# A change to a kernel

A Trainium2 kernel in raw Bass. Each change is traced through the code before it is run; then its result is given, and at the end why.

## The inputs

From the reference program:

~~~python
D_MODEL = 1024
BATCH = 1
SEQ = 256
DEPTH = 2
N_META = 16
BLOCK = 128
PAD = BLOCK - N_META
MLA_HEADS = 8
MLA_NOPE = 64
MLA_ROPE = 32
MLA_QK = MLA_NOPE + MLA_ROPE
MLA_V = 64
Q_LORA = 384
KV_LORA = 256
ROPE_BASE = 10000.0
FOX_HEADS = 8
FOX_DIM = 64
CONV_WIDTH = 3
D_FF = 4 * D_MODEL
EPS = 1e-6
NEG = -1e30
N_EVEN = (DEPTH + 1) // 2
N_ODD = DEPTH // 2
ATTN_SPLITS = (Q_LORA, KV_LORA, MLA_ROPE, FOX_HEADS * FOX_DIM, FOX_HEADS * FOX_DIM, FOX_HEADS * FOX_DIM, FOX_HEADS)
ATTN_IN = Q_LORA + KV_LORA + MLA_ROPE + 3 * FOX_HEADS * FOX_DIM + FOX_HEADS
MIX_OUT = MLA_HEADS * MLA_V + FOX_HEADS * FOX_DIM
N_MIXERS = 2
N_ATTN_LAYERS = (DEPTH + 1) // 2
N_MLSTM_LAYERS = DEPTH // 2
DA_HEADS = 8
DA_HEAD_DIM = 64
DA_V_DIM = 2 * DA_HEAD_DIM
DA_PROJ = 3 * DA_HEADS * 2 * DA_HEAD_DIM
Q_BLOCK = 128
REL_BUCKETS = 32
REL_MAX_DIST = 128
ML_HEADS = 4
ML_V_DIM = D_MODEL // ML_HEADS
ML_QK_DIM = ML_V_DIM // 2
ML_CHUNK = 64
CONV_WIDTH_2 = 4
D_FF_2 = 4 * D_MODEL
def setup_inputs(seed=0):
    out = dict(first_inputs(seed))
    for name, value in second_inputs(seed + 1).items():
        if name != "x":
            out[name + "_2"] = value
    return out
def setup_inputs(seed=0):
    import zlib
    import numpy as np
    out = dict(_drawn_inputs(seed))
    spreads = {}
    factors = {'g_mix': 3.331,
     'g_mlp': 3.057,
     'g_cq': 8.0,
     'g_ckv': 8.0,
     'g_q_mla': 8.0,
     'g_k_mla': 8.0,
     'g_q_fox': 8.0,
     'g_k_fox': 8.0,
     'b_forget': 64.0,
     'attn_lambda_q1_2': 200.0,
     'attn_lambda_k1_2': 3.395,
     'attn_lambda_q2_2': 23.208,
     'mlstm_norm_2': 13.216,
     'mlstm_b_i_2': 200.0,
     'mlstm_conv_b_2': 200.0,
     'mlstm_head_norm_2': 128.321,
     'rel_bias_2': 4.664,
     'attn_norm_2': 8.0,
     'attn_lambda_k2_2': 8.0,
     'attn_subln_2': 8.0,
     'mlp_norm_2': 8.0,
     'mlstm_conv_w_2': 4.613}
    for name, (base, spread) in spreads.items():
        noise = np.random.default_rng([zlib.crc32(name.encode()), seed]).standard_normal(out[name].shape)
        drawn = base * np.exp(spread * noise) if base else spread * noise
        out[name] = __import__('jax').numpy.asarray(drawn.astype(out[name].dtype))
    for name, factor in factors.items():
        out[name] = (out[name] * factor).astype(out[name].dtype)
    return out
~~~

## The kernel

This version passes the check below. Parts that the changes do not touch are left out, as marked.

~~~python
from contextlib import ExitStack
import concourse.bass as bass
from concourse import mybir
F32 = mybir.dt.float32
F32R = mybir.dt.float32r
ALU = mybir.AluOpType
ACT = mybir.ActivationFunctionType
P = 128
D = 1024
KB = D // P
N_META, SEQ = 16, 256
T = N_META + SEQ
HALO = N_META - 2
# ... lines 14 to 21 left out
HEADS = 8
NOPE, ROPE, QK, DV = 64, 32, 96, 64
Q_LORA, KV_LORA = 384, 256
CQB, CKVB = Q_LORA // P, KV_LORA // P
FOX = 64
# ... lines 27 to 29 left out
S = SEQ
TS = S // P
BUCKETS = 32
# ... lines 33 to 37 left out
RING = 4
# ... lines 39 to 50 left out
def shape_constants():
# ... lines 52 to 60 left out
    onehot = np.zeros((BUCKETS + 1, 3 * P), f)
# ... lines 62 to 107 left out
VEC_B = [("attn_norm_2", 8, P), ("attn_subln_2", 1, P), ("mlstm_norm_2", 8, P), ("mlstm_conv_w_2", 32, P),
         ("mlstm_conv_b_2", 8, P), ("mlstm_head_norm_2", 8, P), ("mlp_norm_2", 16, P), ("final_norm_2", 8, P),
         ("mlstm_b_i_2", 1, ML_HEADS), ("mlstm_b_f_2", 1, ML_HEADS)]
def rows_of(vecs):
    at, n = {}, 0
    for name, r, _ in vecs:
        at[name] = n
        n += r
    return at, n
def build(nc, d, out):
    blocks, base = plan()
    n_blocks = len(blocks)
    B = {k: v[0] for k, v in base.items()}
    G = {k: v[1] for k, v in base.items()}
    last_block = {}
    for b, (_, g, _) in enumerate(blocks):
# ... lines 124 to 132 left out
    row_b, nb = rows_of(VEC_B)
    FULL, HALOED, LAST = (0, T), (HALO, T - HALO), (N_META, S)
# ... lines 135 to 140 left out
    with ExitStack() as ctx:
        D_KEYS = 6
        HALF, O_ACT = D // 2, 384
        def sb(name, shape, dt=F32, at=ctx):
            return at.enter_context(nc.sbuf_tensor(name, shape, dt))
        def sem(name):
            return ctx.enter_context(nc.semaphore(name))
        PS = ctx.enter_context(nc.psum_tensor("PS", [P, 8, 512], F32))
        raw = [sb(f"raw{i}", [P, 2 * D]) for i in range(RAW)]
        whi = [sb(f"whi{i}", [P, D], F32R) for i in range(RING)]
        wlo = [sb(f"wlo{i}", [P, D], F32R) for i in range(RING)]
        h = sb("h", [P, KB * T])
        x2, y2 = sb("x2", [P, KB * 2 * T], F32R), sb("y2", [P, KB * 2 * T], F32R)
        xh, xl, yh, yl = (x2, 0), (x2, T), (y2, 0), (y2, T)
        ident, ones = sb("ident", [P, P]), sb("ones", [P, P])
        vrow_a, vrow_b = sb("vrow_a", [na, P]), sb("vrow_b", [nb, P])
        vec_a, vec_b = sb("vec_a", [P, na]), sb("vec_b", [P, nb])
        eps = sb("eps", [P, 2])
        lnv, rstd, rstd2 = sb("lnv", [P, T]), sb("rstd", [P, T]), sb("rstd2", [P, T])
# ... lines 160 to 165 stand in the diff
        rel_many = nc.dram_tensor("rel_many", (P, HEADS * 3 * P), F32, kind="Internal").ap()
        with ExitStack() as s:
            hid2 = sb("hid2", [P, FB * 2 * (T - HALO)], F32R, s)
            hh, hl = (hid2, 0), (hid2, 1)
            h_tok, o_gain, o_sq = sb("h_tok", [P, TS, D], F32, s), sb("o_gain", [P, D], F32, s), sb("o_sq", [P, HALF], F32, s)
            o_tok, o_out = h[:, 0:TS * D].rearrange("p (a d) -> p a d", a=TS), h_tok
            o_sums, o_st = sb("o_sums", [P, TS, 2], F32, s), sb("o_st", [P, 6, TS], F32, s)
        N_Z = 8
# ... lines 174 to 180 stand in the diff
            az = sb("az", [P, N_Z, NT * TQ], F32, s)
            asq, ars = sb("asq", [P, 4, T], F32, s), sb("ars", [P, 4, T], F32, s)
            c2 = sb("c2", [P, (CQB + CKVB) * 2 * T], F32R, s)
            ch, cl = (c2, 0), (c2, T)
            vtok, otok = sb("vtok", [TQ, NT, 2 * HEADS * DV], F32, s), sb("otok", [TQ, 2, NT, P], F32, s)
# ... lines 186 to 206 left out
        with ExitStack() as s:
            mz = sb("mz", [P, 2 * KB * S], F32, s)
            mqk, mt1 = sb("mqk", [P, KB * S], F32, s), sb("mt1", [P, KB * S], F32, s)
            mvt = sb("mvt", [P, TS, D], F32, s)
# ... lines 211 to 213 left out
            m_cut = sb("m_cut", [P, S], F32, s)
            m_e, m_p = sb("m_e", [P, 2, TS, S], F32, s), sb("m_p", [P, 2, TS, S], F32, s)
# ... lines 216 to 222 stand in the diff
            hsq_ready hss hln hrs hnorm vt_t vt_ev
            a_s a_max a_exp a_t a_pt a_o a_half a_on a_ot cc_w0 cc_acc cc_y
            d_rt d_rtok d_zero d_hi d_lo d_s d_max d_exp d_ratio d_first d_prob d_t d_pt d_o d_osq d_ss d_ln d_rs d_res lam_dot lam_exp lam_done
            ms_done mg_zero m_scaled mq_first mq_conv mq_conv_odd mq_odd_step mq_log mq_arg mq_exp mq_done ms_log ms_arg mg_abs mg_ln mg_rows mg_t mg_u
            m_arg m_w m_causal m_s m_pr m_nd m_abs m_dmax m_rden m_hn m_hsq m_ss m_ln m_rs m_out""".split()
        Z = {n: sem(n) for n in names}
        w_hi, w_lo, w_used, psum_read = Z["w_hi"], Z["w_lo"], Z["w_used"], Z["psum_read"]
# ... lines 230 to 265 left out
        def at(buf, n, tok):
            if isinstance(buf, tuple):
                return buf[0][:, bass.ds(n * (2 * T) + (buf[1] + tok[0]), tok[1])]
            return buf[:, bass.ds(n * T + tok[0], tok[1])]
# ... lines 270 to 287 left out
        def gain(n, k):
            which, col = GAIN[n]
            return (vec_a if which == "a" else vec_b)[:, bass.ds(k + col, 1)]
        def va(name, k=0, lo=0, hi=P):
            return vec_a[lo:hi, row_a[name] + k:row_a[name] + k + 1]
        def vb(name, k=0, lo=0, hi=P):
            return vec_b[lo:hi, row_b[name] + k:row_b[name] + k + 1]
        def f32(ap):
            return ap.bitcast(F32)
        def kpn(w):
            return w.rearrange("(k p) n -> p k n", p=P)
        def bank(stage, o):
            if stage == "d_in":
# ... lines 301 to 311 stand in the diff
        QK_AT = (0, 2, 3, 1, 7, 9, 8, 10)
        QK_POOL = (2, 4, 7)
# ... lines 314 to 319 left out
        S_AT = (11, 14, 17, 20)
        D_AT = (13, 16, 19, 22)
# ... lines 322 to 328 stand in the diff
        LATENT = {13: 4, 15: 2, 16: 3, 17: 0, 18: 1}
        LATENT_SQ = (act_r[:, 0, :], act_r[:, 1, :], act_s[:, 0, :], act_s[:, 1, :], tmp[:, 0, :])
# ... lines 331 to 369 left out
        def _(sp):
            def load(g, src, i=0, width=2 * P, kbs=KB):
                if g >= RAW:
                    sp.wait_ge(w_lo, i + (last_block[g - RAW] + 1))
                dst = raw[g % RAW][:, 0:kbs * width].rearrange("p (k c) -> p k c", k=kbs)
                sp.dma_start(dst, src).then_inc(raw_ready[g % RAW], 16)
# ... lines 376 to 378 left out
            def mlp(m):
                with sp.Fori(0, FB // 8) as i:
                    for jj in range(4):
                        load(G[f"up{m}"] + jj, kpn(UPW[m])[:, :, bass.ds(i * D + jj * 2 * P, 2 * P)], i * 8)
                if m == 3:
                    for g in range(16):
                        rows = slice(g % 8 * HALF, (g % 8 + 1) * HALF)
                        load(G["dn3"] + g, kpn(DNW[m][rows, :])[:, :, o_cols(g // 8)], width=4 * P, kbs=4)
                    return
                with sp.Fori(0, 2) as i:
                    for jj in range(8):
                        ng, kc = jj // 4, jj % 4
# ... lines 391 to 400 stand in the diff
            load(G["a_flog"], kpn(wa)[:, :, COL_FLOG:COL_FLOG + HEADS], width=HEADS)
            linear("a_rest", wa, [fv, fq + half, fk + half, fv + half, 4 * P, 2 * P, 0])
# ... lines 403 to 423 left out
            for a in range(TS):
                sp.wait_ge(Z["out_right"], a + 1)
                sp.dma_start(out[0, a * P:(a + 1) * P, O_ACT:D], o_out[:, a, O_ACT:D]).then_inc(Z["out_sent"], 16)
            sp.wait_ge(Z["out_sent"], 2 * 16 * TS)
        @block.scalar
        def _(act):
            A = nc.scalar.activation
            def split_hi(b, i=0, per=8):
                if b >= n_blocks:
                    return
                g = blocks[b][1]
                act.wait_ge(raw_ready[g % RAW], i * (16 * (per // 2 // RAW)) + 16 * (g // RAW + 1))
                if b >= RING:
                    act.wait_ge(w_used, i * per + (b - RING + 1))
                A(part_view(whi, b), raw_view(b), ACT.Copy).then_inc(w_hi, 1)
            def split_hi_half(b, half):
                if half == 0:
                    g = blocks[b][1]
                    act.wait_ge(raw_ready[g % RAW], 16 * (g // RAW + 1))
                    act.wait_ge(w_used, b - RING + 1)
                ins = A(half_view(part_view(whi, b), half), half_view(raw_view(b), half), ACT.Copy)
                if half:
                    ins.then_inc(w_hi, 1)
            def rms(idx, dst, width, count, done, upto):
                act.wait_ge(Z["norm_mm"], idx + 1)
                A(lnv[:, 0:count], PS[:, MISC, 0:count], ACT.Ln, bias=eps[:, 0:1], scale=1.0 / width).then_inc(Z["norm_ln"], 1)
                act.wait_ge(Z["norm_ln"], idx + 1)
                A(dst[:, 0:count], lnv[:, 0:count], ACT.Exp, scale=-0.5).then_inc(done, 1)
# ... lines 452 to 457 left out
            def square(n, k, tok):
                act.wait_ge(Z["acc_ready"], 9 * n + k)
                A(sq[:, k % 2, 0:tok[1]], at(h, k, tok), ACT.Square).then_inc(Z["sq_ready"], 1)
            def residual(n, k, tok, ready, i=0, squared=True):
                kk = i * 4 + k
                act.wait_ge(ready[0], i * 4 + ready[1])
                hold(i)
                A(at(xh, kk, tok), at(h, kk, tok), ACT.Copy, scale=gain(n, kk)).then_inc(Z["x_hi"], 1)
                if not squared:
                    return
                if 9 * n + k > 1:
                    act.wait_ge(Z["acc_ready"], i * 4 + (9 * n + k))
                    hold(i)
                A(sq[:, k % 2, 0:tok[1]], at(h, kk, tok), ACT.Square).then_inc(Z["sq_ready"], 1)
# ... lines 472 to 477 left out
            def mlp(m, tok):
                up, dn, c0 = f"up{m}", f"dn{m}", FB * m
                def up_blocks(i):
                    for j in range(8):
                        if m:
# ... lines 483 to 485 left out
                            A(act_r[:, j % 2, 0:S], tmp[:, j % 2, 0:S], ACT.Relu).then_inc(Z["relu_done"], 1)
                            act.wait_ge(Z["relu_done"], i * 8 + (c0 - FB + j + 1))
                        else:
                            act.wait_ge(w_used, i * 8 + (B[up] + j + 1))
                            act.wait_ge(Z["hid_sq"], i * 8 + (c0 + j + 1))
                            A(act_r[:, j % 2, 0:tok[1]], PS[:, bank(up, j), 0:tok[1]], ACT.Relu).then_inc(psum_read, 1)
                            act.wait_ge(psum_read, i * 8 + (O[up] + j + 1))
                            split_hi(B[up] + j + RING + (8 * i if isinstance(i, int) else 0), 0 if isinstance(i, int) else i, 8)
                        A(hid(hh, i * 8 + j, tok[1]), act_r[:, j % 2, 0:tok[1]], ACT.Square).then_inc(Z["hid_hi"], 1)
# ... lines 495 to 506 left out
                with act.Fori(0, 2) as i:
                    for j in range(16):
                        if j < 15:
                            split_hi(B[dn] + j + RING, i, 16)
                        if j % 8 >= 6:
                            o = 2 * (j // 8) + j % 8 - 6
                            residual(2 * m + 2, o, tok, (Z["h_ready"], 8 * m + o + 1), i)
                    split_hi(B[dn] + 15 + RING, i, 16)
            def out_square(c, a):
                act.wait_ge(Z["out_y"], TS * c + a + 1)
                if 2 * c + a:
                    act.wait_ge(Z["out_sq"], TS * c + a)
# ... lines 519 to 537 stand in the diff
            act.dma_start(rope[QK:P, :], d["c_sin"]).then_inc(Z["mask_in"], 16)
            norm(0, FULL)
            def fox_square(u):
# ... lines 541 to 543 left out
                A(asq[:, u % 4, :], a_z(z_in(FOX_J[u]))[:, 0:T], ACT.Square).then_inc(Z["hsq_ready"], 1)
            def mla_square(v):
                rows = QK if v % 4 < 2 else NOPE
                if v % 2:
                    act.wait_ge(w_used, B["a_uq0"] + v // 2 + 1)
                else:
                    act.wait_ge(Z["a_half"], v // 2 + 1)
                A(asq[0:rows, v % 4, :], PS[0:rows, a_bank(O["a_uk"] + v), 0:T], ACT.Square).then_inc(Z["hsq_ready"], 1)
            def head_rstd(u):
# ... lines 553 to 556 left out
                A(ars[:, u % 4, :], PS[:, MISC, 0:T], ACT.Ln, bias=eps[:, 0:1] if fox else 0.0,
                  scale=1.0 / FOX if fox else 1.0 / QK).then_inc(Z["hln"], 1)
                act.wait_ge(Z["hln"], u + 1)
                A(ars[:, u % 4, :], ars[:, u % 4, :], ACT.Exp, scale=-0.5).then_inc(Z["hrs"], 1)
# ... lines 561 to 564 left out
            def a_exp(n):
# ... lines 566 to 569 left out
                A(a_e[0:rows, n % 3, 0:w], a_sm[0:rows, n % 2, 0:w], ACT.Exp, bias=a_st[0:rows, 1, n:n + 1], scale=-1.0,
                  accum_out=a_st[0:rows, 2, n:n + 1]).then_inc(Z["a_exp"], 1)
            for j in range(A_LEAD):
                if 6 <= j:
                    head_rstd(j - 6)
# ... lines 575 to 581 stand in the diff
                    a_values((j - 8) // 2)
                if j == 5:
                    act.wait_ge(Z["fg_abs"], 1)
                    A(fgate[:, 2, :], fgate[:, 1, :], ACT.Exp, scale=-1.0).then_inc(Z["fg_ln"], 1)
# ... lines 586 to 592 left out
            for n in range(-1, N_A + 3):
# ... lines 594 to 598 left out
                if n >= 8 and (n - 8) % (2 * NT) == 0:
                    p = (n - 8) // (2 * NT)
                    act.wait_ge(Z["a_ot"], p + 1)
                    A(at(yh, (p + 4) % 8, FULL), PS[:, SIDE, 0:T], ACT.Copy).then_inc(Z["y_hi"], 1)
# ... lines 603 to 610 left out
                if 2 <= n <= 12 and n % 2 == 0:
                    act.wait_ge(psum_read, j + 1)
                    if j in LATENT:
# ... lines 614 to 619 stand in the diff
                if n == 10:
                    act.wait_ge(Z["c_row"], 2)
                    A(lnv[:, :], rstd2[:, :], ACT.Ln).then_inc(Z["c_ln"], 1)
                    act.wait_ge(Z["c_ln"], 1)
                    A(lnv[:, :], lnv[:, :], ACT.Exp, scale=-0.5).then_inc(Z["c_ln"], 1)
                if 0 <= n - 16 < N_MLA:
                    head_rstd(HEADS + n - 16)
            for q in range(KB):
                residual(1, q, HALOED, (psum_read, O["a_om"] + q + 1), squared=q < 4)
# ... lines 629 to 635 left out
            act.wait_ge(Z["rel_out"], 16)
            act.dma_start(rel_many, bass.AP(rel_dram.tensor, 0, [[0, P], [1, HEADS * 3 * P]])).then_inc(Z["rel_spread"], 16)
            norm(2, HALOED)
            for j in range(3 * KB):
                f = j % KB
                split_hi(B["c_in"] + j + RING)
                if KB <= j < 2 * KB:
                    act.wait_ge(psum_read, O["c_in"] + j + 1)
                    A(cy[:, f, :], gg[:, f, 0:S], ACT.Copy, scale=va("conv_w", f)).then_inc(Z["cc_w0"], 1)
                if j >= 2 * KB:
                    act.wait_ge(Z["cs_ready"], f + 1)
                    A(at(yh, f, LAST), cs[:, f % 2, :], ACT.Copy).then_inc(Z["y_hi"], 1)
            out_proj("c_out", 3, LAST)
            mlp(1, LAST)
            act.wait_ge(w_used, B["d_in"])
            act.wait_ge(Z["rel_spread"], 16)
            act.dma_start(dbias[:, :, :], bass.AP(rel_many.tensor, P - 1, [[HEADS * 3 * P - 1, P], [3 * P, HEADS], [1, S]]))\
                .then_inc(Z["bias_in"], 16)
# ... lines 654 to 661 left out
            def d_weigh(n):
# ... lines 663 to 665 left out
                A(d_a[:, n % 2, 0:P * (n % TS + 1)], d_map(d_e, n, 0), ACT.Copy, scale=d_st[:, 4, 2 * n:2 * n + 1]).then_inc(Z["d_first"], 1)
            def d_prob_t(n):
                w = P * (n % TS + 1)
                act.wait_ge(Z["d_t"], n + 1)
                A(d_tile_t(n), PS[:, D_T_BANK, 0:w], ACT.Copy).then_inc(Z["d_pt"], 1)
            def d_square(hd):
# ... lines 672 to 674 left out
                A(d_sq[:, hd % 2, :], PS[:, O_BANK[hd], 0:S], ACT.Square).then_inc(Z["d_osq"], 1)
            def d_rstd(hd):
# ... lines 677 to 679 left out
                A(d_rs[:, hd % 2, :], PS[:, MISC, 0:S], ACT.Ln, bias=lam[:, 7:8], scale=1.0 / P).then_inc(Z["d_ln"], 1)
                act.wait_ge(Z["d_ln"], hd + 1)
                A(d_rs[:, hd % 2, :], d_rs[:, hd % 2, :], ACT.Exp, scale=-0.5).then_inc(Z["d_rs"], 1)
            def d_rstd_last():
# ... lines 684 to 688 left out
                A(d_rs[:, :, :], d_rs[:, :, :], ACT.Exp, scale=-0.5).then_inc(Z["d_rs"], 1)
            def d_y_hi(hd):
                act.wait_ge(Z["d_res"], hd + 1)
                A(at(yh, hd, LAST), d_o[:, hd % 2, :], ACT.Copy).then_inc(Z["y_hi"], 1)
# ... lines 693 to 751 left out
            def m_read_values(hd):
# ... lines 753 to 755 left out
                for a in range(TS):
                    A(mvt[:, a, hd * ML_V:(hd + 1) * ML_V], PS[:, bank("m_in", V_LAST[hd] - 1 + a), 0:ML_V], ACT.Copy,
                      scale=m_rt[:, a:a + 1]).then_inc(Z["m_vread"], 1)
# ... lines 759 to 809 left out
                    act.dma_start(m_row[:, 0, :, :], bass.AP(row_dram.tensor, 0, [[0, P], [S, 2], [1, S]])).then_inc(Z["row_in"], 16)
# ... lines 811 to 860 left out
            act.dma_start(o_gain[:, :], bass.AP(d["v_rows_b"].tensor, row_b["final_norm_2"] * P, [[0, P], [1, D]]))\
# ... lines 862 to 876 left out
        def _(dve):
# ... lines 878 to 885 left out
            def stt(o, a, s, b, op0, op1):
                return V.scalar_tensor_tensor(out=o, in0=a, scalar=s, in1=b, op0=op0, op1=op1)
# ... lines 888 to 899 left out
            def split_lo(b, i=0, per=8):
                if b >= n_blocks:
                    return
                dve.wait_ge(w_hi, i * per + (b + 1))
                V.tensor_tensor(part_view(wlo, b), raw_view(b), f32(part_view(whi, b)), ALU.subtract).then_inc(w_lo, 1)
# ... lines 905 to 910 left out
            def low_part(n, k, tok, i=0):
                kk = i * 4 + k
                dve.wait_ge(Z["x_hi"], i * 4 + (8 * n + k + 1))
                stt(at(xl, kk, tok), at(h, kk, tok), gain(n, kk), f32(at(xh, kk, tok)), ALU.mult, ALU.subtract)\
                    .then_inc(Z["x_ready"], 1)
# ... lines 916 to 931 left out
            def mlp(m, tok):
                up, dn, c0 = f"up{m}", f"dn{m}", FB * m
                def up_blocks(i):
                    def hid_low(j):
                        dve.wait_ge(Z["hid_hi"], i * 8 + (c0 + j + 1))
                        dve.wait_ge(Z["hid_sq"], i * 8 + (2 + c0 + j + 1))
                        V.tensor_tensor(hid(hl, i * 8 + j, tok[1]), act_s[:, j % 2, 0:tok[1]],
                                        f32(hid(hh, i * 8 + j, tok[1])), ALU.subtract).then_inc(Z["hid_ready"], 1)
                    for j in range(8):
                        if m:
                            dve.wait_ge(w_used, i * 8 + (B[up] + j + 1))
# ... lines 943 to 955 left out
                if m == 3:
                    for j in range(FB):
# ... lines 958 to 971 left out
                        if j == 20:
                            dve.wait_ge(Z["out_sq"], 2)
                            V.tensor_scalar(o_st[:, 1, :], o_sums[:, :, 0], 1.0 / D, EPS, ALU.mult, ALU.add).then_inc(Z["out_base"], 1)
# ... lines 975 to 977 left out
                with dve.Fori(0, 2) as i:
                    for j in range(16):
                        o = 2 * (j // 8) + j % 8 - 6
                        if j % 8 >= 6:
                            dve.wait_ge(w_used, i * 16 + (B[dn] + j + 1))
# ... lines 983 to 1006 left out
            def out_tile(c, a):
                if c == 0:
                    dve.wait_ge(w_used, B["dn3"] + 16)
                else:
                    dve.wait_ge(Z["out_sum"], a + 1)
                stt(o_tok[:, a, o_cols(c)], PS[:, o_bank(c, a), :], o_st[:, 0, a:a + 1], h_tok[:, a, o_cols(c)], ALU.mult, ALU.add)\
# ... lines 1013 to 1015 left out
                mul(o_out[:, a, o_cols(c)], o_tok[:, a, o_cols(c)], o_gain[:, o_cols(c)]).then_inc(Z["out_g"], 1)
            V.memset(eps[:, 0:1], EPS).then_inc(Z["const_set"], 1)
# ... lines 1018 to 1041 stand in the diff
                                       scalar=0.0, op0=ALU.mult, op1=ALU.add, accum_out=lam[:, n:n + 1]).then_inc(Z["lam_dot"], 1)
# ... lines 1043 to 1049 stand in the diff
            step(V.tensor_scalar(gqs[:, 1:2], va("g_q_mla"), float(QK) ** -0.5, None, ALU.mult))
            def fox_norm(u):
# ... lines 1052 to 1054 left out
                for e in range(2):
                    half = slice(FOX * e, FOX * e + FOX)
                    ins = stt((aq, ak)[k][0:FOX, 2 * a + e, :], z[half, 0:T], gqs[half, 2 * k:2 * k + 1], ars[half, u % 4, :],
# ... lines 1058 to 1068 left out
            def mla_read(v):
# ... lines 1070 to 1079 left out
                mul(a_z(z_mla(v))[:, 0:T], PS[:, a_bank(O["a_uk"] + v), 0:T], (gq if v % 4 < 2 else gkv)[:, :]).then_inc(psum_read, 1)
            def latent_low(j):
# ... lines 1082 to 1084 left out
                stt(at(cl, c, FULL), a_z(z_in(j))[:, 0:T], g, f32(at(ch, c, FULL)), ALU.mult, ALU.subtract).then_inc(Z["c_lo"], 1)
            def a_read(j):
                bk = a_bank(j)
                dve.wait_ge(w_used, B["a_in"] + j + 1)
                if j in (13, 15):
                    dve.wait_ge(Z["vt_t"], (j - 11) // 2)
                elif j >= 9 and j != 14:
                    dve.wait_ge(Z["hnorm"], j - 8 if j < A_LEAD else j - 11)
# ... lines 1093 to 1098 left out
            def a_max(n):
# ... lines 1100 to 1103 left out
                V.tensor_tensor_reduce(out=a_sm[0:rows, n % 2, 0:w], in0=PS[0:rows, 2 + n % 2, 0:w],
                                       in1=amask[0:rows, (NT - 1) * TQ - t0:(NT - 1) * TQ - t0 + w], scale=-1.0, scalar=-3 * NEG,
                                       op0=ALU.add, op1=ALU.min, accum_out=a_st[0:rows, 1, n:n + 1]).then_inc(Z["a_max"], 1)
            for j in range(A_LEAD):
                if j == A_LEAD - 1:
# ... lines 1109 to 1115 stand in the diff
                    step(V.tensor_scalar(fgate[:, 0, :], fgate[:, 0, :], va("b_forget", 0, 0, HEADS), None, ALU.add))
                    stt(fgate[:, 1, :], fgate[:, 0, :], -1.0, fgate[:, 0, :], ALU.mult, ALU.max).then_inc(Z["fg_abs"], 1)
                if j == 6:
                    dve.wait_ge(Z["fg_ln"], 2)
                    step(stt(fgate[:, 1, :], fgate[:, 0, :], 0.0, fgate[:, 2, :], ALU.min, ALU.subtract))
# ... lines 1121 to 1126 left out
                if j == 10:
                    dve.wait_ge(Z["mask_in"], 48)
# ... lines 1129 to 1139 left out
            def a_scale(hd):
# ... lines 1141 to 1146 left out
                V.tensor_tensor(otok[:, p % 2, :, DV * (hd % 2):DV * (hd % 2) + DV],
                                PS[0:TQ, A_O_BANK, 0:NT * DV].rearrange("p (i c) -> p i c", i=NT),
                                a_st[:, 3, part].unsqueeze(2).broadcast_to((TQ, NT, DV)), ALU.mult).then_inc(Z["a_on"], 1)
            def add_out(stage, q, n_half):
                if q % 2:
                    dve.wait_ge(w_used, B[stage] + q // 2 + 1)
# ... lines 1153 to 1480 left out
                    V.tensor_copy(m_rt[:, :], PS[:, MISC, 0:TS]).then_inc(Z["m_rtok"], 1)
# ... lines 1482 to 1514 left out
            for a in range(TS):
# ... lines 1516 to 1519 left out
                V.tensor_scalar(u, o_sums[:, a, 1:2], -0.5 / D, o_st[:, 2, a:a + 1], ALU.mult, ALU.add).then_inc(Z["out_u"], 1)
                dve.wait_ge(Z["out_u"], a + 1)
                dve.wait_ge(Z["out_ln"], 2 * a + 2)
                stt(t, r, u, r, ALU.mult, ALU.mult).then_inc(Z["out_rs"], 1)
                dve.wait_ge(Z["out_rs"], 2 * a + 1)
                stt(r, t, 1.5, r, ALU.add, ALU.mult).then_inc(Z["out_rs"], 1)
                dve.wait_ge(Z["out_rs"], 2 * a + 2)
                dve.wait_ge(Z["out_g"], TS + a + 1)
                V.tensor_scalar(o_out[:, a, O_ACT:D], o_out[:, a, O_ACT:D], r, None, ALU.mult).then_inc(Z["out_right"], 1)
        @block.gpsimd
        def _(pool):
            Gp = nc.gpsimd
            def sums(n, count, loop=False):
                if n >= 1:
                    pool.wait_ge(Z["norm_mm"], n - 1 + 1)
                Gp.memset(acc[:, 0:count], 0.0).then_inc(Z["acc_ready"], 1)
                def add(k, i=0):
                    if n in (3, 5, 7) and k < KB - 1:
                        pool.wait_ge(w_used, B[("c_out", "d_out", "m_out")[n // 2 - 1]] + k + 2)
                        pool.wait_ge(Z["x_ready"], 8 * n + k + 1)
                    elif n in (2, 4, 6) and k < 3:
                        pool.wait_ge(w_used, i * 16 + (B[f"dn{n // 2 - 1}"] + (8, 15, 16)[k]))
                    pool.wait_ge(Z["sq_ready"], i * 4 + (8 * n + k + 1))
                    pool.wait_ge(Z["acc_ready"], i * 4 + (9 * n + k + 1))
                    Gp.tensor_tensor(acc[:, 0:count], acc[:, 0:count], sq[:, k % 2, 0:count], ALU.add).then_inc(Z["acc_ready"], 1)
# ... lines 1545 to 1551 left out
            def squares(m, count):
                up = f"up{m}"
                with pool.Fori(0, FB // 8) as i:
                    for j in range(8):
# ... lines 1556 to 1560 left out
                        Gp.tensor_tensor(act_s[:, j % 2, 0:count], act_r[:, j % 2, 0:count], act_r[:, j % 2, 0:count], ALU.mult)\
                            .then_inc(Z["hid_sq"], 1)
            for n in range(2):
                Gp.memset(act_s[:, n, :], 0.0).then_inc(Z["hid_sq"], 1)
# ... lines 1565 to 1572 stand in the diff
            Gp.memset(bd[:, :], 0.0).then_inc(Z["pool_set"], 1)
            for e in range(2):
# ... lines 1575 to 1593 left out
            for m in (1, 2, 3):
# ... lines 1595 to 1598 left out
                if m == 1:
                    pool.wait_ge(w_used, B["d_in"])
# ... lines 1601 to 1640 left out
        def _(pe):
            mm = nc.tensor.matmul
            def product(b, k, cols, xs_hi, xs_lo, dst, first, last):
                whi_b, wlo_b = cols(whi[b % RING], k), cols(wlo[b % RING], k)
                mm(dst, whi_b, xs_hi, start=first, stop=False)
                mm(dst, whi_b, xs_lo, start=False, stop=False)
                return mm(dst, wlo_b, xs_hi, start=False, stop=last)
# ... lines 1648 to 1650 left out
            def std_cols(buf, k):
                return std(buf[:, :])[:, k, :]
            def free_bank(stage, o, i=0):
                back = 3 if stage == "d_in" or stage == "d_out" and o < 3 else PSR
                if stage == "m_in" and o >= PSR:
                    j = o - PSR
                    if j in V_LAST or j + 1 in V_LAST:
                        hd = (V_LAST.index(j) if j in V_LAST else V_LAST.index(j + 1))
                        pe.wait_ge(Z["m_vread"], TS * hd + 1 + (j in V_LAST))
# ... lines 1660 to 1663 left out
            def linear(stage, j, xhi, xlo, tok, ready=None, i=0, o=None, pair=False):
# ... lines 1665 to 1667 left out
                pe.wait_ge(w_lo, i + (b + 1))
# ... lines 1669 to 1677 left out
                last.then_inc(w_used, 1)
            def linear_first(stage, xhi, xlo, tok, ready, i=0, late=1):
                order = ready[1]
                for some in (order[:-late], order[-late:]):
                    for j in range(2):
                        b = B[stage] + j
                        if some[0] is order[0]:
                            free_bank(stage, j, i)
                            pe.wait_ge(w_lo, i + (b + 1))
# ... lines 1687 to 1691 left out
                        if some[-1] is order[-1]:
                            last.then_inc(w_used, 1)
            def x_blocks(n):
                return Z["x_ready"], [(k, 8 * n + k + 1) for k in range(KB)]
            def norm(n, count, src=None):
# ... lines 1697 to 1699 left out
                pe.wait_ge(Z["acc_ready"], 9 * n + 9)
                if idx >= 1:
                    pe.wait_ge(Z["norm_read"], idx)
                mm(PS[:, MISC, 0:count], ones[:, :], acc[:, 0:count], start=True, stop=True).then_inc(Z["norm_mm"], 1)
# ... lines 1704 to 1712 left out
            def mlp(m, tok):
# ... lines 1714 to 1722 left out
                with pe.Fori(0, 2) as i:
                    for j in range(16):
# ... lines 1725 to 1728 left out
                        pe.wait_ge(w_lo, i * 16 + (b + 1))
                        pe.wait_ge(Z["hid_ready"], 2 + FB * m + KB * (kc + 1))
                        for k in range(KB):
                            kk = kc * KB + k
                            if m:
                                last = paired(b, k, hid(hh, kk, S), both_hid(kk, S), PS[:, bank(dn, o), :], kk == 0, kk == FB - 1)
                            else:
# ... lines 1736 to 1759 stand in the diff
                    pe.wait_ge(psum_read, o - back + 1)
            def a_block(j, ks):
                b = B["a_in"] + j
                if ks[0] == 0:
# ... lines 1764 to 1771 stand in the diff
            def a_up(v):
                o, b = O["a_uk"] + v, B["a_uq0"] + v // 2
                kbs, first = (CQB, 0) if v % 4 < 2 else (CKVB, CQB)
                a_free(o)
                pe.wait_ge(w_lo, b + 1)
                pe.wait_ge(Z["c_lo"], 5)
                for k in range(kbs):
                    last = product(b, k, half_cols(v), at(ch, first + k, FULL), at(cl, first + k, FULL), PS[:, a_bank(o), 0:T],
                                   k == 0, k == kbs - 1)
                last.then_inc(w_used if v % 2 else Z["a_half"], 1)
            def a_part(stage, q, ks):
                o, b = O[stage] + q, B[stage] + q // 2
                if ks[0] == 0:
                    a_free(o)
                    pe.wait_ge(w_lo, b + 1)
# ... lines 1787 to 1791 left out
                if ks[-1] == 3:
                    last.then_inc(w_used if q % 2 else Z["a_half"], 1)
# ... lines 1794 to 1853 left out
            def a_output(n):
# ... lines 1855 to 1860 left out
                for k in range(i + 1):
                    keys = tiles96()[k][1]
                    last = mm(PS[0:TQ, A_O_BANK, i * DV:(i + 1) * DV], a_pT[0:keys, n % 2, k * TQ:(k + 1) * TQ],
                              vtok[0:keys, k, hd * DV:(hd + 1) * DV], start=(k == 0), stop=(k == i))
                last.then_inc(Z["a_o"], 1)
            def a_join(p):
# ... lines 1867 to 1869 left out
                if p >= 1:
                    pe.wait_ge(Z["y_ready"], p)
# ... lines 1872 to 1883 stand in the diff
                if j in (7, 9):
                    a_values((j - 7) // 2)
            for n in range(N_A + 2):
# ... lines 1887 to 1896 left out
                if n == 5:
                    pe.wait_ge(Z["c_sq"], 2)
                    pe.wait_ge(Z["hln"], HEADS)
                    mm(PS[:, MISC, 0:T], ones[NOPE:QK, :], kpe[NOPE:QK, 2, :], start=True, stop=True).then_inc(Z["c_sum"], 1)
# ... lines 1901 to 1935 left out
            def d_values_in(j):
                b = B["d_in"] + j
                half = 0 if j + 1 in D_V_AT else 1
                pe.wait_ge(w_lo, b + 1)
# ... lines 1940 to 1951 left out
                last.then_inc(w_used, 1)
# ... lines 1953 to 2212 left out
~~~

## The check

Each version is built for the chip and then run in the instruction-level simulator with its race detector on. The run must end, and the outputs must be finite and agree with the reference within bounds. A version can fail by a data race, a semaphore race, a deadlock, NaN or inf, wrong values, a read of memory that it has not written, or a refusal by the build. The simulator fills memory that was never written with NaN and refuses most reads of bytes that still belong to an earlier tile.

## Change 1, to the kernel above

~~~diff
--- before.py
+++ after.py
@@ -160,6 +160,7 @@
         sq, acc = sb("sq", [P, 2, T]), sb("acc", [P, T])
         act_r, act_s = sb("act_r", [P, 2, T]), sb("act_s", [P, 2, T])
         tmp = sb("tmp", [P, 2, T])
+        rel_rows = act_r[0:HEADS, :, :].rearrange("p a t -> p (a t)")[:, 0:3 * P]
         lam = sb("lam", [P, 12])
         rel_dram = nc.dram_tensor("rel_dram", (HEADS, 3 * P), F32, kind="Internal").ap()
         row_dram = nc.dram_tensor("row_dram", (ML_HEADS, 2, S), F32, kind="Internal").ap()
@@ -174,7 +175,6 @@
         with ExitStack() as s:
             x_tok, meta_tok = sb("x_tok", [P, TS, D], F32, s), sb("meta_tok", [N_META, D], F32, s)
             onehot, rel = sb("onehot", [BUCKETS + 1, 3 * P], F32, s), sb("rel", [BUCKETS + 1, HEADS], F32, s)
-            rel_rows = sb("rel_rows", [HEADS, 3 * P], F32, s)
             lam_in, lam_tmp = sb("lam_in", [P, 4, DV], F32, s), sb("lam_tmp", [P, 2, DV], F32, s)
         with ExitStack() as s:
             aq, ak = sb("aq", [P, HEADS, T], F32, s), sb("ak", [P, HEADS, T], F32, s)
@@ -216,7 +216,7 @@
             m_h, m_sq = sb("m_h", [P, 2, 2, S], F32, s), sb("m_sq", [P, 2, S], F32, s)
             m_d, m_rs = sb("m_d", [P, 2, S], F32, s), sb("m_rs", [P, 2, S], F32, s)
         raw_ready = [sem(f"raw_ready{i}") for i in range(RAW)]
-        names = """w_hi w_lo w_used psum_read const_in vec_in x_in lam_in_s rel_in rel_out mask_in rel_spread bias_in m_rt_mm m_rtok m_vread row_out row_in rows_in
+        names = """w_hi w_lo w_used psum_read const_in vec_in x_in lam_in_s x_right rel_in rel_mm rel_read rel_out mask_in rel_spread bias_in m_rt_mm m_rtok m_vread row_out row_in rows_in
             relu_done dn_scaled out_half cs_ready const_set pool_set pro_t pro_ev h_ready x_hi x_ready sq_ready acc_ready norm_mm norm_ln norm_read rstd_ready
             y_hi y_ready hid_hi hid_sq hid_ready dve_step out_gain_in out_rt out_r2 out_tr out_sum out_y out_g out_sq out_base out_ln out_u out_rs out_left out_right out_sent
             c_hi c_lo c_sq c_sum c_row c_ln gq_set fg_abs fg_ln fg_rows fg_sent
@@ -301,11 +301,16 @@
                 return o % 3
             return (O[stage] + o + 1) % PSR
         def a_bank(o):
+            if o in (4, 5):
+                return o + 2
             return (o + 1) % PSR if o < A_LEAD or o >= O["a_om"] else (o + 1) % 2
+        def x_bank(k):
+            return (k + 1) % 8
         N_A = 2 * HEADS * NT
         N_D = HEADS * TS
         M_BLOCKS = 3 * KB + 1
         M_TAIL = 3
+        WARM = 24
         M_GATE = 4
         M_LAST = 22
         M_Z = (0, 1, 4, 5, None, 16, 17, 2, 3, 6, 7, 18, 19, 8, 9, 20, 21, 10, 11, 22, 23, 12, 13, 14, 15)
@@ -322,7 +327,7 @@
         G_AT = (16, 20)
         L_AT = (13, 14, 17, 19, 21)
         og = mz[:, KB * S:2 * KB * S]
-        N_PRO = 3
+        N_PRO = 2
         A_LEAD = 13
         T_BANK, A_O_BANK, SIDE = 5, 6, 7
         FOX_J = (0, 1, 2, 3, 7, 8, 9, 10)
@@ -391,10 +396,9 @@
                         w = kpn(DNW[m][kc * D:(kc + 1) * D, :])
                         load(G[f"dn{m}"] + jj, w[:, :, bass.ds(i * (4 * P) + ng * 2 * P, 2 * P)], i * 16)
             wa = d["w_in_attn"][0]
-            sp.dma_start(x_tok[:, :, :], d["x"][0].rearrange("(a p) n -> p a n", p=P)).then_inc(Z["x_in"], 16)
-            sp.dma_start(meta_tok[:, :], d["meta_tokens"]).then_inc(Z["x_in"], 16)
-            sp.dma_start(vrow_a[:, :], d["v_rows_a"]).then_inc(Z["vec_in"], 16)
-            sp.dma_start(vrow_b[:, :], d["v_rows_b"]).then_inc(Z["vec_in"], 16)
+            x_rows = d["x"][0].rearrange("(a p) n -> p a n", p=P)
+            sp.dma_start(x_tok[:, :, 0:HALF], x_rows[:, :, 0:HALF]).then_inc(Z["x_in"], 16)
+            sp.dma_start(x_tok[:, :, HALF:D], x_rows[:, :, HALF:D]).then_inc(Z["x_right"], 16)
             half = HEADS * FOX // 2
             fq, fk, fv = (COL_FQ + n * HEADS * FOX for n in range(3))
             linear("a_in", wa, [fq, fk])
@@ -519,19 +523,40 @@
                 A(o_sq[:, :], o_tok[:, a, o_cols(c)], ACT.Square, accum_out=o_sums[:, a, c:c + 1]).then_inc(Z["out_sq"], 1)
             nc.scalar.preload_act_table_set("natural_log_exp_and_others")
             act.dma_start(ident[:, :], d["c_ident"]).then_inc(Z["const_in"], 16)
+            act.dma_start(vrow_a[:, :], d["v_rows_a"]).then_inc(Z["vec_in"], 16)
+            act.dma_start(meta_tok[:, :], d["meta_tokens"]).then_inc(Z["x_in"], 16)
+            act.dma_start(vrow_b[:, :], d["v_rows_b"]).then_inc(Z["vec_in"], 16)
             act.dma_start(onehot[:, :], d["c_onehot"]).then_inc(Z["rel_in"], 16)
             act.dma_start(rel[0:BUCKETS, :], d["rel_bias_2"]).then_inc(Z["rel_in"], 16)
             for n, name in enumerate(("attn_lambda_q1_2", "attn_lambda_k1_2", "attn_lambda_q2_2", "attn_lambda_k2_2")):
                 act.dma_start(lam_in[:, n, :], bass.AP(d[name].tensor, 0, [[0, P], [1, DV]])).then_inc(Z["lam_in_s"], 16)
-            for k in range(KB):
-                residual(0, k, FULL, (Z["pro_ev"], N_PRO + k + 1))
-                if k == 2:
-                    split_hi(0)
-            for b in range(1, RING):
+            def x_high(k):
+                act.wait_ge(Z["pro_t"], N_PRO + k + 1)
+                A(at(xh, k, FULL), PS[:, x_bank(k), 0:T], ACT.Copy, scale=gain(0, k)).then_inc(Z["x_hi"], 1)
+            def x_square(k):
+                act.wait_ge(Z["pro_ev"], N_PRO + k + 1)
+                if k > 1:
+                    act.wait_ge(Z["acc_ready"], k)
+                A(sq[:, k % 2, 0:T], at(h, k, FULL), ACT.Square).then_inc(Z["sq_ready"], 1)
+            act.wait_ge(Z["pro_ev"], 1)
+            for k in range(KB // 2):
+                x_high(k)
+            split_hi(0)
+            split_hi(1)
+            for k in range(KB // 2, KB):
+                x_high(k)
+            split_hi(2)
+            for k in range(KB // 2):
+                x_square(k)
+            split_hi(3)
+            for k in range(KB // 2, KB):
+                x_square(k)
+            for b in (4, 5):
                 split_hi(b)
             act.wait_ge(Z["lam_dot"], 2)
             A(lam[:, 2:4], lam[:, 0:2], ACT.Exp).then_inc(Z["lam_exp"], 1)
-            act.dma_start(rel_dram, rel_rows[:, :]).then_inc(Z["rel_out"], 16)
+            act.wait_ge(Z["rel_read"], 1)
+            act.dma_start(rel_dram, rel_rows).then_inc(Z["rel_out"], 16)
             act.wait_ge(Z["pro_t"], N_PRO + KB)
             act.dma_start(amask[:, :], d["c_mask"]).then_inc(Z["mask_in"], 16)
             act.dma_start(rope[NOPE:QK, :], d["c_cos"]).then_inc(Z["mask_in"], 16)
@@ -575,7 +600,8 @@
                 if j == A_LEAD - 1:
                     act.wait_ge(Z["pool_set"], 10)
                     a_exp(0)
-                split_hi(B["a_in"] + j + RING)
+                if j >= 2:
+                    split_hi(B["a_in"] + j + RING)
                 if j in FOX_J:
                     fox_square(FOX_J.index(j))
                 if j in (8, 10):
@@ -614,6 +640,7 @@
                         c = LATENT[j]
                         g = va("g_cq", c) if c < CQB else va("g_ckv", c - CQB)
                         A(at(ch, c, FULL), a_z(z_in(j))[:, 0:T], ACT.Copy, scale=g).then_inc(Z["c_hi"], 1)
+                        act.wait_ge(Z["rel_out"], 16)
                         A(LATENT_SQ[c], a_z(z_in(j))[:, 0:T], ACT.Square).then_inc(Z["c_sq"], 1)
                     else:
                         A(kpe[NOPE:QK, 2, :], kpe[NOPE:QK, 0, :], ACT.Square).then_inc(Z["c_sq"], 1)
@@ -1018,24 +1045,38 @@
             V.memset(eps[:, 1:2], 1e-37).then_inc(Z["const_set"], 1)
             V.memset(ones[:, :], 1.0).then_inc(Z["const_set"], 1)
             V.memset(rel[BUCKETS:BUCKETS + 1, :], NEG).then_inc(Z["const_set"], 1)
+            dve.wait_ge(Z["const_set"], 4)
+            V.tensor_copy(wlo[RING - 1][:, 0:2 * P].rearrange("p (a c) -> p a c", a=2), ones[:, :].unsqueeze(1).broadcast_to((P, 2, P)))\
+                .then_inc(Z["const_set"], 1)
             for n in range(2):
                 V.memset(tmp[:, n, :], 0.0).then_inc(Z["hid_ready"], 1)
-            dve.wait_ge(Z["pro_t"], 1)
+            def x_low(k):
+                dve.wait_ge(Z["x_hi"], k + 1)
+                stt(at(xl, k, FULL), PS[:, x_bank(k), 0:T], gain(0, k), f32(at(xh, k, FULL)), ALU.mult, ALU.subtract)\
+                    .then_inc(Z["x_ready"], 1)
+            def x_copy(k):
+                dve.wait_ge(Z["x_hi"], k + 1)
+                V.tensor_copy(at(h, k, FULL), PS[:, x_bank(k), 0:T]).then_inc(Z["pro_ev"], 1)
+            dve.wait_ge(Z["pro_t"], 2)
             V.tensor_copy(vec_a[:, :], PS[:, 0, 0:na]).then_inc(Z["pro_ev"], 1)
-            dve.wait_ge(Z["pro_t"], 2)
-            V.tensor_copy(vec_b[:, :], PS[:, 1, 0:nb]).then_inc(Z["pro_ev"], 1)
-            dve.wait_ge(Z["pro_t"], 3)
-            V.tensor_scalar(rel_rows[:, :], PS[0:HEADS, 2, 0:3 * P], float(DV) ** 0.5, None, ALU.mult).then_inc(Z["pro_ev"], 1)
-            for k in range(KB):
-                dve.wait_ge(Z["pro_t"], N_PRO + k + 1)
-                V.tensor_copy(at(h, k, FULL), PS[:, 4 + k % 4, 0:T]).then_inc(Z["pro_ev"], 1)
-                if k >= 1:
-                    low_part(0, k - 1, FULL)
-                if k == 3:
-                    split_lo(0)
-            low_part(0, KB - 1, FULL)
-            for b in range(1, RING):
+            V.tensor_copy(vec_b[:, :], PS[:, 0, P:P + nb]).then_inc(Z["pro_ev"], 1)
+            dve.wait_ge(Z["pro_ev"], 1)
+            for k in range(KB // 2):
+                x_low(k)
+            x_copy(0)
+            split_lo(0)
+            x_copy(1)
+            split_lo(1)
+            for k in range(KB // 2, KB):
+                x_low(k)
+            x_copy(2)
+            split_lo(2)
+            for k in range(3, KB):
+                x_copy(k)
+            for b in (3, 4, 5):
                 split_lo(b)
+            dve.wait_ge(Z["rel_mm"], 1)
+            V.tensor_scalar(rel_rows, PS[0:HEADS, 5, 0:3 * P], float(DV) ** 0.5, None, ALU.mult).then_inc(Z["rel_read"], 1)
             dve.wait_ge(Z["lam_in_s"], 64)
             for n in range(2):
                 V.tensor_tensor_reduce(out=lam_tmp[:, n, :], in0=lam_in[:, 2 * n, :], in1=lam_in[:, 2 * n + 1, :], scale=1.0,
@@ -1043,7 +1084,6 @@
             dve.wait_ge(Z["lam_dot"], 2)
             norm(0, FULL)
             dve.wait_ge(Z["pro_t"], N_PRO + KB)
-            dve.wait_ge(Z["rel_out"], 16)
             for lo in (0, FOX):
                 V.tensor_scalar(gqs[lo:lo + FOX, 0:1], va("g_q_fox", 0, 0, FOX), float(FOX) ** -0.5, None, ALU.mult)
                 V.tensor_scalar(gqs[lo:lo + FOX, 2:3], va("g_k_fox", 0, 0, FOX), 1.0, None, ALU.mult)
@@ -1109,7 +1149,7 @@
                     dve.wait_ge(Z["pool_set"], 10)
                     a_max(0)
                 a_read(j)
-                if j < A_LEAD - 1:
+                if 2 <= j < A_LEAD - 1:
                     split_lo(B["a_in"] + j + RING)
                 if j == 4:
                     dve.wait_ge(psum_read, O["a_in"] + 5)
@@ -1565,8 +1605,9 @@
             sums(0, T)
             pool.wait_ge(Z["pro_t"], N_PRO + KB)
             pool.wait_ge(Z["acc_ready"], 9)
+            pool.wait_ge(Z["rel_mm"], 1)
             Gp.memset(aq[FOX:FOX + 2, :, :], 1.0).then_inc(Z["pool_set"], 1)
-            pool.wait_ge(Z["rel_out"], 16)
+            pool.wait_ge(Z["lam_dot"], 2)
             pool.wait_ge(Z["pool_set"], 1)
             Gp.memset(ak[FOX:FOX + 2, :, :], 1.0).then_inc(Z["pool_set"], 1)
             pool.wait_ge(Z["pool_set"], 2)
@@ -1736,24 +1777,29 @@
                                 last = product(b, k, std_cols, hid(hh, kk, tok[1]), hid(hl, kk, tok[1]),
                                                PS[:, bank(dn, o), 0:tok[1]], kk == 0, kk == FB - 1)
                         last.then_inc(w_used, 1)
+            pe.wait_ge(Z["const_set"], 5)
+            for _ in range(WARM):
+                mm(PS[:, 7, 0:2 * P], wlo[RING - 1][:, 0:P], wlo[RING - 1][:, 0:2 * P], start=True, stop=True)
             pe.wait_ge(Z["const_in"], 16)
-            pe.wait_ge(Z["const_set"], 4)
             pe.wait_ge(Z["vec_in"], 32)
             nc.tensor.transpose(PS[:, 0, 0:na], vrow_a[:, :], ident[0:na, 0:na]).then_inc(Z["pro_t"], 1)
-            nc.tensor.transpose(PS[:, 1, 0:nb], vrow_b[:, :], ident[0:nb, 0:nb]).then_inc(Z["pro_t"], 1)
-            pe.wait_ge(Z["rel_in"], 32)
-            mm(PS[0:HEADS, 2, 0:3 * P], rel[:, :], onehot[:, :], start=True, stop=True).then_inc(Z["pro_t"], 1)
+            nc.tensor.transpose(PS[:, 0, P:P + nb], vrow_b[:, :], ident[0:nb, 0:nb]).then_inc(Z["pro_t"], 1)
             pe.wait_ge(Z["x_in"], 32)
             for k in range(KB):
                 cols = slice(k * P, (k + 1) * P)
-                if k >= 4:
-                    pe.wait_ge(Z["pro_ev"], N_PRO + k - 3)
-                nc.tensor.transpose(PS[:, 4 + k % 4, 0:N_META], meta_tok[:, cols], ident[0:N_META, 0:N_META])
+                if k == KB // 2:
+                    pe.wait_ge(Z["x_right"], 16)
+                if k == KB - 1:
+                    pe.wait_ge(Z["pro_ev"], N_PRO)
+                nc.tensor.transpose(PS[:, x_bank(k), 0:N_META], meta_tok[:, cols], ident[0:N_META, 0:N_META])
                 for a in range(TS):
-                    last = nc.tensor.transpose(PS[:, 4 + k % 4, N_META + a * P:N_META + (a + 1) * P], x_tok[:, a, cols], ident[:, :])
+                    last = nc.tensor.transpose(PS[:, x_bank(k), N_META + a * P:N_META + (a + 1) * P], x_tok[:, a, cols], ident[:, :])
                 last.then_inc(Z["pro_t"], 1)
             def a_free(o):
                 back = PSR if o < A_LEAD or o >= O["a_om"] + 4 else 2
+                if o < 6:
+                    pe.wait_ge(Z["pro_ev"], N_PRO + (1, 2, 3, 8, 6, 7)[o])
+                    return
                 if 2 <= o - O["a_om"] < 4:
                     pe.wait_ge(Z["a_max"], N_A - 3 + o - O["a_om"])
                 elif o >= back:
@@ -1764,8 +1810,6 @@
                     a_free(j)
                     pe.wait_ge(w_lo, b + 1)
                 for k in ks:
-                    if j == 0:
-                        pe.wait_ge(Z["x_ready"], k + 1)
                     last = product(b, k, std_cols, at(xh, k, FULL), at(xl, k, FULL), PS[:, a_bank(j), 0:T], k == 0, k == KB - 1)
                 if ks[-1] == KB - 1:
                     last.then_inc(w_used, 1)
@@ -1872,12 +1916,29 @@
                 for i, (t0, rows) in enumerate(tiles96()):
                     last = nc.tensor.transpose(PS[:, SIDE, t0:t0 + rows], otok[0:rows, p % 2, i, :], ident[0:rows, 0:rows])
                 last.then_inc(Z["a_ot"], 1)
-            for j in range(A_LEAD):
+            for j in range(2):
+                a_free(j)
+            for some in (range(KB // 2), range(KB // 2, KB)):
+                for j in range(2):
+                    if some[0] == 0:
+                        pe.wait_ge(w_lo, B["a_in"] + j + 1)
+                    for k in some:
+                        if j == 0:
+                            pe.wait_ge(Z["x_ready"], k + 1)
+                        last = product(B["a_in"] + j, k, std_cols, at(xh, k, FULL), at(xl, k, FULL), PS[:, a_bank(j), 0:T],
+                                       k == 0, k == KB - 1)
+                    if some[-1] == KB - 1:
+                        last.then_inc(w_used, 1)
+            for j in range(2, A_LEAD):
                 if j == A_LEAD - 1:
                     pe.wait_ge(Z["fg_sent"], 32)
                     a_scores(0)
                 a_block(j, range(KB))
-                if j == 1:
+                if j == 2:
+                    pe.wait_ge(Z["pro_ev"], N_PRO + 5)
+                    pe.wait_ge(Z["rel_in"], 32)
+                    mm(PS[0:HEADS, 5, 0:3 * P], rel[:, :], onehot[:, :], start=True, stop=True).then_inc(Z["rel_mm"], 1)
+                if j == 3:
                     norm(0, T)
                 if j >= 5:
                     head_sums(j - 5)
~~~

### Trace

1. Hunks in diff order.
 - `rel_rows` becomes a view of `act_r[0:8]`, 384 of 544 columns; its scratch tensor goes.
 - New semaphores: `x_right`, `rel_mm`, `rel_read`.
 - `a_bank(4)`, `a_bank(5)` become 6, 7; `x_bank(k) = (k+1) % 8`; `WARM = 24`; `N_PRO = 2`.
 - SP loads `x_tok` in two halves; ACT loads `vrow_a`, `meta_tok`, `vrow_b`.
 - ACT: `x_high`, `x_square` and `split_hi(0..5)` interleaved; `rel_read` before the `rel_dram` DMA; `rel_out` before `LATENT_SQ`.
 - DVE: ones into `wlo[3]`, `x_low`, `x_copy`, late `rel_rows`; its `rel_out` wait goes.
 - Pool: waits on `rel_mm` and `lam_dot`.
 - PE: warm matmuls, vectors in bank 0, interleaved blocks 0 and 1, `rel` product in bank 5 after block 2, `norm(0)` after block 3.

2. Load counts. `x_in` gets 16 from SP's left half and 16 from ACT's `meta_tok`; PE waits for 32, so only both complete satisfy it. The right half has its own `x_right`, waited at k = 4, whose columns start at 512 = HALF. `vec_in` receives 32 and is waited at 32. No partial count is used.

3. Warm-up. `const_set` reaches 4 by eps twice, ones, rel. DVE waits for 4, then writes `wlo[3][:, 0:256]`, giving 5. PE waits for 5 and reads exactly columns 0:128 and 0:256, so no unwritten bytes. Can `split_lo(3)` overwrite them while warm matmuls run? DVE has passed `dve.wait_ge(Z["pro_t"], 2)`, and those transposes follow the warm matmuls; the Trainium skill's TensorE page says MATMULs start and complete in program order. That wait closes the overwrite. Bank 7 is next written by PE itself (k = 6).

4. Vectors. `nb` = 8+1+8+32+8+8+16+8+1+1 = 91, so 128:219 fits bank 0. DVE reads after `pro_t` 2, so no transpose into bank 0 is in flight. The next writer of bank 0 is k = 7, behind `pro_ev` ≥ 2, meaning both copies are done. The second transpose may clear written bits but not the data of the first.

5. Banks for x: k = 0..7 use 1..7, 0. PE finishes k at `pro_t` 3+k. ACT `x_high(k)` waits for that, DVE `x_low(k)` and `x_copy(k)` wait for `x_hi` k+1. ACT and DVE thus never read one bank together. The operands are one PSUM input plus SBUF `xh`, which is legal. `gain(0, k)` needs its vector: if it is `vec_a`, `pro_ev` 1 covers it on both engines; the GAIN table is left out, though the vector names put the first layer's gains in rows a.

6. Block banks. o = 0: bank 1, waits `pro_ev` 3, x_copy(0). o = 1: bank 2, waits 4. o = 2: bank 3, waits 5. o = 3 waits 10, which is x_copy(7) in bank 0; that suits PSR = 4 (its line is left out). o = 4: bank 6, waits 8, x_copy(5). o = 5: bank 7, waits 9, x_copy(6). With PSR 4, o = 6 is bank 3 and waits `psum_read` 3, block 2. o = 7 is bank 0 and waits for 4, block 3. o = 8 and 9 are banks 1 and 2 with waits 5 and 6, beyond blocks 0 and 1. o = 12 is bank 1, wait 9, block 8. All releases match.

7. Do other users meet banks 4 to 7? `norm(0)` writes MISC after block 3, whose `a_free` asked for all ten `pro_ev`. The rel product in bank 5 waits for `pro_ev` 7, x_copy(4). Its reader runs on DVE before any `a_read`, so PE at block 6, past `psum_read` 3, is behind that read. `a_values` from j = 7 is left out; its first value block is 5, whose read would also follow those of banks 6 and 7.

8. Deadlock, run by hand. ACT: x_high 0..3, hi 0, 1, x_high 4..7, hi 2, squares 0..3, hi 3, squares 4..7, hi 4, 5. DVE: low 0..3, copy 0, lo 0, copy 1, lo 1, low 4..7 (needs `x_hi` 8, no square before it on ACT), copy 2, lo 2 (hi 2 precedes ACT's squares), copies 3..7, lo 3 (ACT needs `pro_ev` 6, given by copy 3). hi 4 needs `w_used` 1: PE block 0 needs `x_ready` 8 and `w_lo` 2, both given. lo 4 and 5 follow. DVE then waits for `rel_mm`; PE needs block 2, with `w_lo` 3 and `pro_ev` 5. It arrives. ACT waits for `lam_dot` 2 and `rel_read`, both from DVE before its norm. PE `norm(0)` needs `acc_ready` 9, from Pool, whose squares ACT issued earlier. No cycle.

9. Squares. `x_square(k)` for k > 1 waits `acc_ready` k. Memset gives 1 and add(k-2) gives k, so the sq slot is free. In the loops, blocks 4 and 5 are already split; `j >= 2` continues at block 6 on ACT and DVE alike, so `w_hi` and `w_lo` keep their counts.

10. PE interleaving. Blocks 0 and 1 accumulate in separate banks, k = 0..3 then 4..7, first flag at k = 0 only. The x waits under j = 0 cover j = 1 on the same queue. `w_used` rises in block order.

11. Scratch reuse. In bytes: x_tok 0:8192, meta 8192:12288, onehot to 13824, rel to 13856, lam_in to 14880, lam_tmp to 15392. If the regions share a start, `aq` (8704) and `ak` (8704) cover all of them. Pool's `aq` memset waits `pro_t` 10 and `rel_mm`; its `ak` memset adds `lam_dot` 2. DVE passed `rel_mm`, `lam_in_s` 64 and `pro_t` 10 before `gqs` or `aq` writes. ACT's mask DMAs follow `rel_read`, `lam_dot` and `pro_t` 10. The removed DVE `rel_out` wait protected only the old rel_rows bytes.

12. New home of rel_rows. Who writes `act_r` while the DMA reads it? The first printed writer is `LATENT_SQ` for c = 0 or 1 on ACT, behind `act.wait_ge(Z["rel_out"], 16)`. Pool's opening memsets touch `act_s`, DVE's touch `tmp`. The view is 384 columns, all written before `rel_read`.

13. Weighing. No printed line gives a race, a cycle or an unwritten read. The riskiest new access is block 3's matmul into bank 0, closed by `pro_ev` ≥ 10; next is `rel_rows` in `act_r`, closed by the `rel_out` wait. Left-out lines (PSR, MISC, `a_values`) carry the remaining risk. The forecast is that the version passes.

Verdict before the run: it passes the check (chance of passing: 84 in 100).

### Result

The version passed the check. It also gave the right result on a Trainium2 chip.

## Why change 1 passed

A near version failed with a data race:

~~~text
PsumBankConflict: PSUM bank conflict (core 0): DVE READ(PS) and the earlier PE WRITE(PS) both use PSUM bank 0, partitions 0-31, and nothing orders them: the earlier instruction is PE instruction #26 and engine DVE is only synchronized with PE instructions through #25.
Prior Instruction I-8276 :  PE Matmult out=[dt.float32@PS_set+128:[[4096, 128], [1, 91]]] in=[dt.float32@ident_set:[[128, 91], [1, 91]], dt.float32@vrow_b_set:[[128, 91], [1, 128]]] start_tensor_calc=True stop_tensor_calc=True is_transpose=True tile_size=(128, 128) tile_position=(0, 0)  update:S[pro_t]++1
[cut]
~~~

From that version to this one:

~~~diff
--- before.py
+++ after.py
@@ -1058,7 +1058,6 @@
                 dve.wait_ge(Z["x_hi"], k + 1)
                 V.tensor_copy(at(h, k, FULL), PS[:, x_bank(k), 0:T]).then_inc(Z["pro_ev"], 1)
-            dve.wait_ge(Z["pro_t"], 1)
+            dve.wait_ge(Z["pro_t"], 2)
             V.tensor_copy(vec_a[:, :], PS[:, 0, 0:na]).then_inc(Z["pro_ev"], 1)
-            dve.wait_ge(Z["pro_t"], 2)
             V.tensor_copy(vec_b[:, :], PS[:, 0, P:P + nb]).then_inc(Z["pro_ev"], 1)
             dve.wait_ge(Z["pro_ev"], 1)
~~~

The easiest place to break is PSUM bank 0. The change moves the second vector transpose from bank 1 to `PS[:, 0, P:P + nb]`, beside `PS[:, 0, 0:na]`. PE therefore writes columns 128 to 218 of a bank that DVE is about to read for `vec_a`.

Disjoint columns are no protection. The Trainium skill's PSUM page (PSUM bank collisions) says two engines on one bank and quadrant collide even at disjoint columns. `dve.wait_ge(Z["pro_t"], 2)` keeps it right, because it stands before both copies and each transpose adds 1 to `pro_t`.

The near version waited only for 1 before the `vec_a` copy and for 2 before the `vec_b` copy. Its message names the write as the 91-column transpose of `vrow_b` at `PS_set+128`, PE instruction #26, with DVE synchronized only through #25. The 24 warm matmuls make the two transposes #25 and #26, which agrees. The reader is likely the `vec_a` copy, since the copy of `vec_b` had its own wait for 2.

In the kernel before the change the staggered waits were safe because the two transposes used banks 0 and 1. The near version was not run on a chip; by the skill page such an overlap there raises an error and can corrupt the read.

The trace in hindsight. The forecast was right. Step 4 decided it: "DVE reads after `pro_t` 2, so no transpose into bank 0 is in flight", which is exactly what the near version lacked. Step 13 named block 3's write into bank 0 as the riskiest access instead, though step 4 had already closed the pair that failed. Recounted: `nb` is 91, the x banks are 1 to 7 then 0, and the releases for blocks 0 to 5 are `pro_ev` 3, 4, 5, 10, 8, 9. Step 6 assumed PSR = 4, step 5 the GAIN table, step 7 the bodies of `a_values` and the MISC bank; these lines are left out. The pass on these inputs leaves no failure from them in this version.

To carry over. When outputs that had separate PSUM banks are packed into one, check that a reader on another engine waits for every write into that bank and quadrant that does not itself wait for the read, not only for the columns it reads.
